# A change to a kernel

A Trainium2 kernel in raw Bass. Each change is traced through the code before it is run; then its result is given, and at the end why.

## The inputs

From the reference program:

~~~python
D_MODEL = 2048
BATCH = 1
SEQ = 512
DEPTH = 1
D_MIX = D_MODEL
HEAD_DIM = 64
RWKV_WIDTH = D_MIX // 2
FOX_WIDTH = D_MIX - RWKV_WIDTH
RWKV_HEADS = RWKV_WIDTH // HEAD_DIM
FOX_HEADS = FOX_WIDTH // HEAD_DIM
DECAY_LORA = max(32, int(round(1.8 * D_MODEL ** 0.5 / 32)) * 32)
ICLR_LORA = max(32, int(round(1.8 * D_MODEL ** 0.5 / 32)) * 32)
GATE_LORA = max(32, int(round(0.6 * D_MODEL ** 0.8 / 32)) * 32)
RWKV_COLS = 3 * RWKV_WIDTH + DECAY_LORA + ICLR_LORA + GATE_LORA
FOX_COLS = 3 * FOX_WIDTH + FOX_HEADS
N_IN = RWKV_COLS + FOX_COLS
D_FF = -(-(8 * D_MODEL) // (3 * 256)) * 256
PLE_DIM = 256
BLOCK_Q = 128
RMS_EPS = 1e-6
GN_EPS = 64e-5
kernel_name = "rwkv7_fox_hybrid_layer"
~~~

The reference program's inputs, by name, type and shape:

~~~text
x: float32 [1, 512, 2048]
p: float32 [1, 1, 512, 256]
attn_norm_g: float32 [1, 2048]
w_in: float32 [1, 2048, 6608]
shift_mu: float32 [1, 3520]
w0: float32 [1, 1024]
w2: float32 [1, 96, 1024]
a0: float32 [1, 1024]
a2: float32 [1, 96, 1024]
g2: float32 [1, 256, 1024]
k_k: float32 [1, 1024]
k_a: float32 [1, 1024]
r_k: float32 [1, 16, 64]
lnx_g: float32 [1, 1024]
lnx_b: float32 [1, 1024]
q_norm_g: float32 [1, 64]
k_norm_g: float32 [1, 64]
fgate_b: float32 [1, 16]
w_out: float32 [1, 2048, 2048]
ffn_norm_g: float32 [1, 2048]
w_gate: float32 [1, 2048, 5632]
w_up: float32 [1, 2048, 5632]
w_down: float32 [1, 5632, 2048]
ple_proj: float32 [1, 256, 2048]
ple_norm_g: float32 [1, 2048]
ple_gate_norm_g: float32 [1, 2048]
ple_gate_w: float32 [1, 2048, 2048]
ple_gate_b: float32 [1, 2048]
~~~

## The kernel

This version passes the check below. Parts that the changes do not touch are left out, as marked.

~~~python
import math
import concourse.bass as bass
from concourse import mybir
F32 = mybir.dt.float32
F32R = mybir.dt.float32r
BF16 = mybir.dt.bfloat16
U32 = mybir.dt.uint32
ALU = mybir.AluOpType
ACT = mybir.ActivationFunctionType
AX = mybir.AxisListType
P = 128
SEQ = 512
D_MODEL = 2048
KT = D_MODEL // P
HALF = KT // 2
TT = SEQ // P
HD = 64
GROUPS = 4
GH = 4
LORA = 96
LORA_SLABS = 4
GROUP_SLABS = 12
IN_SLABS = LORA_SLABS + GROUPS * GROUP_SLABS
OUT_SLABS = D_MODEL // P
D_FF = 5632
CHUNKS = 4
# ... lines 27 to 33 stand in the diff
PROJ_TILES = 8
N_GATE = N_PROJ + PROJ_SLABS
TILE_GATE = N_PROJ + PROJ_SLABS * PROJ_TILES
CH = 64
SB = 16
LEVELS = 2
# ... lines 40 to 45 stand in the diff
X_SLOTS, D_SLOTS = (42, 47), (44, 49)
CHAIN_SLOT, CHAIN_STEP = 52, 5
U_AT, STATE_AT = 2, 3
NORM_X, NORM_FFN, NORM_GATE, NORM_E = 1, 2, 3, 4
DECAY = math.exp(-0.5)
RMS_EPS, GN_EPS = 1e-6, 64e-5
C_ID, C_ONE, C_BLK, C_I64, C_MASK, C_LEVEL = 0, P, 2 * P, 3 * P, 3 * P + CH, 3 * P + 3 * CH
C_I16 = C_LEVEL + 2 * LEVELS * CH
C_COL = C_I16 + SB * SB
# ... lines 55 to 60 left out
NG_PAR = 10
# ... lines 62 to 64 left out
def layer(nc, d):
    sems = {}
    def S(name):
        if name not in sems:
            sems[name] = nc.alloc_semaphore(name)
        return sems[name]
# ... lines 71 to 80 left out
    y_dram = f32("y_scratch", [KT, P, SEQ]).ap()
# ... lines 82 to 84 left out
    at = [(nc.sbuf_base + 63) // 64 * 64]
    def sb(name, shape, dt=F32):
        size = math.prod(shape[1:]) * (2 if dt == BF16 else 4)
        t = nc.alloc_sbuf_tensor_at(name, shape, dt, offset=at[0])
        at[0] += (size + 31) // 32 * 32
        assert at[0] <= nc.sbuf_usable_end, (name, at[0], nc.sbuf_usable_end)
        return t
    raw = sb("raw", [P, 2, HALF * P])
    w_hi = sb("w_hi", [P, 4, HALF * P], F32R)
    w_lo = sb("w_lo", [P, 4, HALF * P], F32R)
# ... lines 95 to 101 left out
    in_hi = sb("in_hi", [P, KT, SEQ], F32R)
    in_lo = sb("in_lo", [P, KT, SEQ], F32R)
    shared = at[0]
    at[0] = first
# ... lines 106 to 113 left out
    assert at[0] <= shared
    at[0] = first
    e_t = sb("e_t", [P, KT, SEQ])
    acc_e = sb("acc_e", [P, SEQ])
    rstd_e = sb("rstd_e", [P, SEQ])
# ... lines 119 to 192 stand in the diff
        a, w = PAR[name]
        return par[:, a:a + w]
    def const(c, n=P):
        return consts[:, c:c + n]
    def repeated(c, width, count):
        return consts[:, c:c + width].unsqueeze(1).to_broadcast([P, count, width])
    ident = consts[:, C_I64:C_I64 + CH]
    CB_RMS, CB_GN, CB_KK = range(3)
    cb = lambda i: ccol[:, i:i + 1]
    raw_landed = [S("raw_landed_first_half"), S("raw_landed_second_half")]
    hi_ready, lo_ready, weights_used = S("hi_ready"), S("lo_ready"), S("weights_used")
    tile_evacuated = S("tile_evacuated")
    ring_slots = lambda n_par, half: 2 * n_par + half
# ... lines 206 to 212 stand in the diff
            act.wait_ge(raw_landed[half], 16 * (n + 1))
            after(act, weights_used, 2 * n + half - 3)
            nc.scalar.activation(w_hi[:, ring_slots(par2, half), 0:cols[half]], raw[:, half, 0:cols[half]],
                                 ACT.Copy).then_inc(hi_ready, 1)
    def subtract_slab(dve, n, par2, cols=(HALF * P, HALF * P), halves=(0, 1)):
        for half in halves:
            dve.wait_ge(hi_ready, 2 * n + half + 1)
            s = ring_slots(par2, half)
            nc.vector.tensor_tensor(w_lo[:, s, 0:cols[half]], raw[:, half, 0:cols[half]],
                                    w_hi[:, s, 0:cols[half]].bitcast(F32), ALU.subtract).then_inc(lo_ready, 1)
    def three_products(out, s, col, x_hi, x_lo, start, stop, between=()):
        w_h, w_l = w_hi[:, s, col:col + P], w_lo[:, s, col:col + P]
        nc.tensor.matmul(out, w_h, x_hi, start=start, stop=False, skip_group_check=True)
        for _ in between:
            pass
        nc.tensor.matmul(out, w_h, x_lo, start=False, stop=False, skip_group_check=True)
        return nc.tensor.matmul(out, w_l, x_hi, start=False, stop=stop, skip_group_check=True)
    def multiply_slab(pe, n, par2, x_hi, x_lo, kts=(HALF, HALF), side=None, input_ready=None):
        after(pe, tile_evacuated, n - 1)
        kt = 0
        for half in range(2):
            pe.wait_ge(lo_ready, 2 * n + half + 1)
            for k in range(kts[half]):
                burst = iter(side(kt) or ()) if side is not None else iter(())
                next(burst, None)
                if input_ready is not None:
                    input_ready(kt)
                last = three_products(psum[par2][:], ring_slots(par2, half), k * P, x_hi[:, kt, :], x_lo[:, kt, :],
                                      kt == 0, kt == sum(kts) - 1, burst)
                kt += 1
            last.then_inc(weights_used, 1)
# ... lines 244 to 249 left out
    def both_heads(out, weights, moving, start, stop, done=None):
        for h in range(2):
            ins = nc.tensor.matmul(out[hp(h)], weights[hp(h)], moving[hp(h)], start=start, stop=stop,
                                   skip_group_check=True)
# ... lines 254 to 256 left out
        ft, kind = s // 3, s % 3
# ... lines 258 to 291 left out
    def pe_fox_values(pe, g, ft):
        pe.wait_ge(tile_evacuated, LORA_SLABS + GROUP_SLABS * g + GROUP_SLABS - 1 + ft)
        for tt in range(TT):
            last = nc.tensor.transpose(aux[:, tok(tt)], u_t[:, 1 + tt * P:1 + (tt + 1) * P], const(C_ID))
        last.then_inc(S("fox_v_turned"), 1)
    def pe_fox_prep(pe, s, kt, g):
# ... lines 298 to 303 left out
        if c < 4:
# ... lines 305 to 309 left out
            nc.tensor.matmul(aux[:], const(C_BLK), t1[:], start=True, stop=True).then_inc(S("fox_sum_done"), 1)
# ... lines 311 to 313 left out
    mean_bank, var_bank, gate_bank = (b5, b6), (b7, b5), (b6, b7)
    def pe_finish(pe, s, kt, gp):
        if s != 0:
            return
        if kt in (1, 2):
            ft = kt - 1
            pe.wait_ge(S("Y_ready"), NC * gp + NC)
            nc.tensor.matmul(mean_bank[ft][:], const(C_BLK), AR[:, ft, 1, :], start=True, stop=True
                             ).then_inc(S("y_sum_done"), 1)
        if kt == 2:
            pe.wait_ge(S("fox_v_tok_ready"), 2 * gp + 1)
            pe_fox_values(pe, gp, 1)
# ... lines 326 to 332 stand in the diff
            if ft == 0:
                pe.wait_ge(S("g2_landed"), 16 * (gp + 1))
                pe.wait_ge(S("sig_g_ready"), 2)
                pe.wait_ge(S("y_centered"), 2 * gp + 2)
            else:
                pe.wait_ge(S("y_log_ready"), 2 * gp + 1)
            for k in range(2):
                last = nc.tensor.matmul(gate_bank[ft][:], g2_t[:, k, tok(ft)], sig_g[:, k, :], start=k == 0,
                                        stop=k == 1)
            last.then_inc(S("g_done"), 1)
    def attention_item(s, kt, part):
        st = KT * s + kt - ITEMS_START - PARTS[part]
        return st // ITEM_STEPS if st % ITEM_STEPS == 0 and 0 <= st < 4 * TT * ITEM_STEPS else None
    def pe_attention(pe, s, kt, gp):
        q = attention_item(s, kt, "scores")
        if q is not None:
            j, i = q // TT, q % TT
            if q == 0:
                pe.wait_ge(S("fox_qk_ready"), 4 * gp + 4)
# ... lines 352 to 358 left out
            nc.tensor.matmul(bank[:, tok(i)], id16[:, 0:P], id16[:, P:2 * P],
                             start=False, stop=True, skip_group_check=True).then_inc(S("scores_done"), 1)
        q = attention_item(s, kt, "turn")
        if q is not None:
# ... lines 363 to 370 left out
            for kb in range(i + 1):
                last = nc.tensor.transpose(pt_bank[q % 2][:, tok(kb)], probs[:, q % 2, tok(kb)], const(C_ID))
# ... lines 373 to 399 left out
        if st not in GRAM_SLOTS:
# ... lines 401 to 416 left out
        if st in X_SLOTS:
# ... lines 418 to 427 left out
        if st in D_SLOTS:
# ... lines 429 to 497 left out
    def act_rwkv_prep(act, s, kt, g):
        ft, kind = s // 3, s % 3
# ... lines 500 to 508 left out
        if kind == 0 and kt == 12:
# ... lines 510 to 516 left out
            nc.scalar.activation(st_scale[:, ft, 0:NC - 1], small[:, 0:NC - 1], ACT.Exp,
                                 scale=-DECAY).then_inc(S("decays_ready"), 1)
# ... lines 519 to 537 left out
    def act_fox_values(act, gf, ft):
        act.wait_ge(S("fox_v_turned"), gf + 1)
        nc.scalar.activation(fv_tok[:, :, tok(ft)], aux[:].rearrange("p (t c) -> p t c", t=TT), ACT.Copy
                             ).then_inc(S("fox_v_tok_ready"), 1)
    def act_fox_prep(act, s, kt, g):
# ... lines 543 to 545 left out
        if 0 <= c < 4 and kt == 2:
            act.wait_ge(tile_evacuated, LORA_SLABS + GROUP_SLABS * g + s)
            nc.scalar.activation(t1[:], u_t[:, 1:SEQ + 1], ACT.Square).then_inc(S("fox_square_ready"), 1)
        if 0 <= c < 4 and kt == 5:
# ... lines 550 to 553 left out
            nc.scalar.activation(t2[:], t2[:], ACT.Exp, scale=-0.5).then_inc(S("fox_rstd_ready"), 1)
        if c == 4 and kt == 5:
            act_fox_values(act, 2 * g, 0)
    def act_finish(act, s, kt, gp):
        if s != 0:
            return
        if kt == 2:
            act_fox_values(act, 2 * gp + 1, 1)
# ... lines 562 to 576 stand in the diff
        if q is not None:
            n = (q % TT + 1) * P
            act.wait_ge(S("max_ready"), 16 * gp + q + 1)
            if q >= 2:
                act.wait_ge(S("probs_turned"), 16 * gp + q - 1)
            nc.scalar.activation(probs[:, q % 2, 0:n], s_bank[q % 2][:, 0:n], ACT.Exp,
                                 bias=small[:, 8 + q % 2:9 + q % 2], accum_out=small[:, 10 + q % 2:11 + q % 2]
                                 ).then_inc(S("probs_ready"), 1)
        q = attention_item(s, kt, "turn")
        if q is not None:
            j, i = q // TT, q % TT
            n = (i + 1) * P
            act.wait_ge(S("probs_turned"), 16 * gp + q + 1)
            if i == 0 and j == 2:
                act.wait_ge(S("pv_done"), 4 * gp + j)
            nc.scalar.activation(probs_T[j % 2][:, 0:i + 1, tok(i)],
                                 pt_bank[q % 2][:, 0:n].rearrange("p (k c) -> p k c", c=P), ACT.Copy
                                 ).then_inc(S("probs_T_ready"), 1)
    by_chunk = lambda ap: ap.rearrange("p (f c) -> p f c", c=CH)
    def act_recurrence(act, s, kt, g):
        st = slot_of(s, kt)
        c, k = chain_step(st)
        if st in X_SLOTS:
            m = X_SLOTS.index(st)
            for half in range(2):
                act.wait_ge(S("X_done"), 2 * (4 * g + 2 * m + half + 1))
# ... lines 603 to 623 left out
        ft, kind = (s - 1) // 3, (s - 1) % 3
# ... lines 625 to 665 left out
        ft, kind = s // 3, s % 3
# ... lines 667 to 709 left out
    def dve_arrival_fox(dve, s, g):
        n = LORA_SLABS + GROUP_SLABS * g + s - 1
        c = s - 7
        if c >= 1:
            if c <= 4:
                dve.wait_ge(S("fox_qk_ready"), 4 * g + c)
        if c == 5:
            dve.wait_ge(S("fox_v_turned"), 2 * g + 1)
        evacuate(dve, n, (s - 1) % 2).then_inc(tile_evacuated, 1)
    def dve_fox_prep(dve, s, kt, g):
        c = s - 7
        if 0 <= c < 4 and kt == 6:
# ... lines 722 to 727 left out
            ins.then_inc(S("fox_qk_ready"), 1)
    def dve_finish(dve, s, kt, gp):
        if s != 0:
            return
        if kt in (1, 2):
            ft = kt - 1
            dve.wait_ge(S("y_sum_done"), 2 * gp + ft + 1)
            nc.vector.scalar_tensor_tensor(out=AR[:, ft, 1, :], in0=mean_bank[ft][:], scalar=-1.0 / HD,
                                           in1=AR[:, ft, 1, :], op0=ALU.mult, op1=ALU.add
                                           ).then_inc(S("y_centered"), 1)
# ... lines 738 to 747 stand in the diff
                                           ).then_inc(S("y_plus_bonus"), 1)
        if kt in (8, 11):
            ft = (kt - 8) // 3
            dve.wait_ge(S("g_done"), 2 * gp + ft + 1)
            dve.wait_ge(S("y_plus_bonus"), 2 * gp + ft + 1)
            nc.vector.tensor_tensor(AR[:, ft, 1, :], AR[:, ft, 1, :], gate_bank[ft][:], ALU.mult
                                    ).then_inc(S("y_rwkv_ready"), 1)
    def dve_attention(dve, s, kt, gp):
        q = attention_item(s, kt, "scores")
        if q is not None:
            dve.wait_ge(S("scores_done"), 16 * gp + q + 1)
            nc.vector.tensor_reduce(small[:, 8 + q % 2:9 + q % 2], s_bank[q % 2][:, 0:(q % TT + 1) * P], AX.X,
                                    ALU.max, negate=True).then_inc(S("max_ready"), 1)
        q = attention_item(s, kt, "scale")
        if q is not None:
            dve.wait_ge(S("probs_ready"), 16 * gp + q + 1)
            nc.vector.reciprocal(small[:, 12 + q % 2:13 + q % 2], small[:, 10 + q % 2:11 + q % 2]
                                 ).then_inc(S("rsum_ready"), 1)
        q = attention_item(s, kt, "values")
        if q is not None and q % (2 * TT) == 2 * TT - 1:
            j = q // TT
            dve.wait_ge(S("pv_done"), 4 * gp + j + 1)
            if j == 1:
                dve.wait_ge(S("o_stored"), 32 * gp + 1)
            nc.vector.tensor_copy(o_t[:, j // 2, :], b7[:]).then_inc(S("o_ready"), 1)
# ... lines 773 to 776 left out
        st = slot_of(s, kt)
# ... lines 778 to 809 left out
        if st in D_SLOTS:
# ... lines 811 to 860 left out
        st = slot_of(s, kt)
        if st < NC // 2:
            pool_clear(pool, NC // 2 + st, g)
        if st in (4, 5):
# ... lines 865 to 922 left out
    def pool_arrival_lora(pool, m):
        pool.wait_ge(tile_evacuated, m + 1)
        nc.gpsimd.tensor_tensor(t1[:], u_t[:, 0:SEQ], u_t[:, 1:SEQ + 1], ALU.subtract).then_inc(S("shift_ready"), 1)
    def hn_steps(gain):
        def on_act(act, o, tile, idx, norm):
            act.wait_ge(tile_evacuated, tile + 1)
# ... lines 929 to 932 left out
            nc.scalar.activation(sq_s[:], h_t[:, o, :], ACT.Square).then_inc(S("h_squared"), 1)
# ... lines 934 to 938 left out
        def on_pool(pool, idx):
            pool.wait_ge(S("h_squared"), idx + 1)
            nc.gpsimd.tensor_tensor(acc_h[:], acc_h[:], sq_s[:], ALU.add).then_inc(S("h_summed"), 1)
# ... lines 942 to 945 left out
    gate_slab_cols = (HALF * P, HALF * P)
    down_cols = tuple(k * P for k in DOWN_HALVES)
    def pairs(eng, count, body):
        with eng.Fori(0, count - 1) as i:
            body(i, False)
        body(count - 1, True)
    def group_loop(eng, group):
# ... lines 953 to 970 stand in the diff
    with nc.Block() as block:
        @block.sync
        def _(sp):
            sp.dma_start(par[:], d["params"]).then_inc(S("par_landed"), 16)
            x_quarter = lambda i: d["xT"][4 * i:4 * i + 4].rearrange("k p t -> p k t")
            for i in range(4):
                if i < 2:
                    sp.dma_start(raw[:, i, :], d["w_mix"][0][:, i * HALF * P:(i + 1) * HALF * P]
                                 ).then_inc(raw_landed[i], 16)
                sp.dma_start(x_raw[:, 4 * i:4 * i + 4, :], x_quarter(i)).then_inc(S(f"input_landed_{i}"), 16)
            load_slab(sp, 1, d["w_mix"][1])
            sp.dma_start(ones[:], d["consts"][:, C_ONE:C_ONE + P]).then_inc(S("ones_landed"), 16)
            sp.dma_start(ccol[:], d["consts"][:, C_COL:C_COL + 8]).then_inc(S("ones_landed"), 16)
            sp.dma_start(consts[:], d["consts"]).then_inc(S("consts_landed"), 16)
            sp.dma_start(id16[:], d["id16"]).then_inc(S("consts_landed"), 16)
            def load_params(g):
                sp.dma_start(g_par[:], d["g_params"][g]).then_inc(S("g_par_landed"), 16)
# ... lines 988 to 991 left out
            sp.wait_ge(S("in_ready"), KT)
# ... lines 993 to 1011 left out
            def take_blocks(g):
                sp.wait_ge(S("M_ready"), NC * g + NC)
                for hb in range(P // SB):
                    rows, cols = slice(SB * hb, SB * hb + SB), slice(SB * hb % CH, SB * hb % CH + SB)
# ... lines 1016 to 1019 left out
            def return_blocks(g):
# ... lines 1021 to 1026 left out
                for hb in range(P // SB):
                    rows, cols = slice(SB * hb, SB * hb + SB), slice(SB * hb % CH, SB * hb % CH + SB)
                    sp.dma_start(VT_t[rows, :, cols], solved_dram[hb].rearrange("w i r c -> r (w i) c")
                                 ).then_inc(S("solved_landed"), 16)
            def group(g, gp):
                for s in range(GROUP_SLABS):
# ... lines 1033 to 1045 left out
                    if s == 6:
                        sp.dma_start(g2_t[:], d["g2"][g]).then_inc(S("g2_landed"), 16)
                        sp.wait_ge(S("c_stored"), 32)
                        sp.wait_ge(S("aug_ones_ready"), 2)
                        cg = bass.ds(GH * g, GH) if gp is not None else slice(0, GH)
                        sp.dma_start(q_aug[HD + 1:HD + 2, :, :], c_dram[0:1, cg, :]).then_inc(S("c_rows_landed"), 16)
                        sp.dma_start(k_aug[HD:HD + 1, :, :], c_dram[1:2, cg, :]).then_inc(S("c_rows_landed"), 16)
                    if s == 7:
                        return_blocks(g)
            group_loop(sp, group)
            sp.wait_ge(weights_used, 2 * N_OUT)
# ... lines 1057 to 1071 stand in the diff
            sp.dma_start(p_raw[:], d["pT"]).then_inc(S("p_landed"), 16)
            with sp.Fori(2, 2 * CF) as i:
                load_slab(sp, N_FFN + i, d["w_gu"][i])
            with sp.Fori(0, OUT_SLABS) as o:
                load_slab(sp, down_base(0) + o, d["w_down"][o], down_cols)
            with sp.Fori(1, CHUNKS) as c:
                with sp.Fori(0, 2 * CF) as i:
# ... lines 1079 to 1086 left out
        def _(pe):
            for n in range(LORA_SLABS):
                multiply_slab(pe, n, n % 2, in_hi, in_lo,
                              input_ready=(lambda kt: pe.wait_ge(S("in_ready"), kt + 1)) if n == 0 else None)
                if n == 1:
# ... lines 1092 to 1095 left out
                    for i in range(2):
                        last = nc.tensor.matmul(aux[:], ones[:], acc_x[:, i, :], start=i == 0, stop=i == 1,
                                                skip_group_check=True)
                    last.then_inc(S("norm_summed"), 1)
            def group(g, gp):
                for s in range(GROUP_SLABS):
                    def side(kt):
                        if s < 6:
                            if gp is not None:
                                pe_attention(pe, s, kt, gp)
                                pe_finish(pe, s, kt, gp)
                            yield from pe_rwkv_prep(pe, s, kt, g)
                        else:
                            yield from pe_fox_prep(pe, s, kt, g)
# ... lines 1110 to 1141 stand in the diff
                        if first and j == 0:
                            pe.wait_ge(S("hn_ready"), kt + 1)
                        if first and j == 0 and kt == 15:
                            pe.wait_ge(S("h_summed"), KT + 1)
                            nc.tensor.matmul(aux[:], ones[:], acc_h[:], start=True, stop=True,
                                             skip_group_check=True).then_inc(S("norm_summed"), 1)
                    multiply_slab(pe, ffn_base(c) + 2 * i + j, j, hn_hi, hn_lo, side=side)
            def down(c):
                with pe.Fori(0, OUT_SLABS // 2) as i:
                    for j in range(2):
                        def side(kt):
                            if j == 0 and kt == 0:
                                pe.wait_ge(S("low_part_ready"), 2 + CF * c + DOWN_HALVES[0])
                            if j == 0 and kt == DOWN_HALVES[0]:
                                pe.wait_ge(S("low_part_ready"), 2 + CF * c + CF)
# ... lines 1157 to 1166 left out
            for u in range(PROJ_SLABS):
                for r in range(PROJ_TILES):
# ... lines 1169 to 1172 left out
                    for k in range(2):
                        last = three_products(psum[tile % 2][:], ring_slots(u % 2, r // 4), ((r % 4) * 2 + k) * P,
# ... lines 1175 to 1180 left out
            def gate_slab(o, j, first):
                def side(kt):
                    if first and kt == 15:
                        pe.wait_ge(S("e_summed"), KT)
                        pe.wait_ge(S("norm_ready"), NORM_GATE)
                        nc.tensor.matmul(aux[:], ones[:], acc_e[:], start=True, stop=True,
                                         skip_group_check=True).then_inc(S("norm_summed"), 1)
# ... lines 1188 to 1196 left out
        def _(act):
# ... lines 1198 to 1211 left out
            def rstd(dst, norm):
# ... lines 1213 to 1216 left out
                nc.scalar.activation(dst[:], dst[:], ACT.Exp, scale=-0.5).then_inc(S("norm_ready"), 1)
# ... lines 1218 to 1223 left out
            def group(g, gp):
                for s in range(GROUP_SLABS):
                    if s == 0 and gp is None:
                        act_arrival_lora(act, LORA_SLABS - 1)
                    for kt in range(KT):
                        if s < 6:
                            if gp is not None:
                                act_attention(act, s, kt, gp)
                                act_finish(act, s, kt, gp)
                            act_rwkv_prep(act, s, kt, g)
                        else:
                            act_fox_prep(act, s, kt, g)
                            act_recurrence(act, s, kt, g)
# ... lines 1237 to 1266 stand in the diff
                    n = ffn_base(c) + 2 * i + j
                    round_slab(act, n + 2, j, down_cols if last else gate_slab_cols)
                    t = CF * c + i
                    if j == 0:
                        act.wait_ge(tile_evacuated, n + 1)
                        nc.scalar.activation(silu_s[:], gate_s[:], ACT.Silu).then_inc(S("silu_ready"), 1)
                    else:
                        act.wait_ge(S("act_product_ready"), t + 1)
                        nc.scalar.activation(act_hi[:, i, :], up_s[:], ACT.Copy).then_inc(S("act_hi_ready"), 1)
# ... lines 1276 to 1282 left out
            for k in range(2):
                nc.scalar.activation(p_hi[:, k, :], p_raw[:, k, :], ACT.Copy).then_inc(S("p_hi_ready"), 1)
# ... lines 1285 to 1289 left out
            for u in range(PROJ_SLABS):
                for r in range(PROJ_TILES):
                    t = PROJ_TILES * u + r
                    act.wait_ge(tile_evacuated, N_PROJ + t + 1)
# ... lines 1294 to 1314 left out
        def _(dve):
# ... lines 1316 to 1345 left out
            def group(g, gp):
                for s in range(GROUP_SLABS):
# ... lines 1348 to 1356 left out
                    for kt in range(KT):
                        if s < 6:
                            if gp is not None:
                                dve_attention(dve, s, kt, gp)
                                dve_finish(dve, s, kt, gp)
                            dve_rwkv_prep(dve, s, kt, g)
                            cut_next_slab(s, kt, g)
                        else:
                            cut_next_slab(s, kt, g)
                            dve_fox_prep(dve, s, kt, g)
# ... lines 1367 to 1401 stand in the diff
                    n = ffn_base(c) + 2 * i + j
                    subtract_slab(dve, n + 2, j, down_cols if last else gate_slab_cols)
                    t = CF * c + i
                    dve.wait_ge(weights_used, 2 * n + 2)
                    if j == 0:
                        nc.vector.tensor_tensor(gate_s[:], psum[0][:], rstd_h[:], ALU.mult
                                                ).then_inc(tile_evacuated, 1)
                    else:
                        dve.wait_ge(S("low_part_ready"), 2 + t)
                        nc.vector.tensor_tensor(up_s[:], psum[1][:], rstd_h[:], ALU.mult
                                                ).then_inc(tile_evacuated, 1)
                        dve.wait_ge(tile_evacuated, n + 1)
# ... lines 1414 to 1419 left out
            def down_pair(c, i, last, final):
                for j in range(2):
                    o, n = 2 * i + j, down_base(c) + 2 * i + j
                    next_cols = gate_slab_cols if last else down_cols
# ... lines 1424 to 1473 left out
        def _(pool):
# ... lines 1475 to 1528 left out
            with pool.Fori(0, OUT_SLABS) as o:
                pool.wait_ge(S("out_ready"), o + 1)
                pool.dma_start(d["out"][o], h_t[:, o, :]).then_inc(S("out_stored"), 16)
            pool.wait_ge(S("out_stored"), 16 * OUT_SLABS)
def tiles(w):
    k, n = w.shape
    return w.reshape(k // P, P, n // P, P).transpose(2, 1, 0, 3).reshape(n // P, P, k)
def columns(v):
    return v.reshape(-1, P).T
def kernel(x, p, attn_norm_g, w_in, shift_mu, w0, w2, a0, a2, g2, k_k, k_a, r_k, lnx_g, lnx_b, q_norm_g,
# ... lines 1539 to 1543 left out
    A = lambda v: np.asarray(v)[0]
# ... lines 1545 to 1549 left out
    z = lambda *s: np.zeros(s, np.float32)
    parts = [wi[:, lora0:lora0 + LORA], wi[:, f0:f0 + 16], z(D_MODEL, P - LORA - 16),
             wi[:, lora0 + LORA:lora0 + 2 * LORA], z(D_MODEL, P - LORA), wi[:, lora0 + 2 * LORA:fox0]]
    for g in range(GROUPS):
        for ft in range(2):
            c = P * (2 * g + ft)
            parts += [wi[:, RW + c:RW + c + P], wi[:, c:c + P], wi[:, 2 * RW + c:2 * RW + c + P]]
# ... lines 1557 to 1563 stand in the diff
        PROJ_SLABS, P, D_MODEL)
    par = z(P, N_PAR)
    put = lambda name, v: par.__setitem__((slice(None), slice(PAR[name][0], PAR[name][0] + v.shape[1])), v)
    for name, v in (("attn_g", attn_norm_g), ("ffn_g", ffn_norm_g), ("gate_g", ple_gate_norm_g),
                    ("ple_g", ple_norm_g), ("gate_b", ple_gate_b)):
        put(name, columns(A(v)))
# ... lines 1570 to 1590 left out
    consts = np.concatenate([m.astype(np.float32) for m in mats] + [col], 1)
    import ml_dtypes
    id16 = np.concatenate([(i == j).astype(np.float32), np.where(j > i, np.float32(-1e30), np.float32(0))], 1
# ... lines 1594 to 1596 left out
        "w_mix": w_mix, "w_gu": gu, "w_down": down, "ple_proj": proj, "ple_gate": tiles(A(ple_gate_w)),
# ... lines 1598 to 1610 left out
~~~

## The check

Each version is built for the chip and then run in the instruction-level simulator with its race detector on. The run must end, and the outputs must be finite and agree with the reference within bounds. A version can fail by a data race, a semaphore race, a deadlock, NaN or inf, wrong values, a read of memory that it has not written, or a refusal by the build. The simulator fills memory that was never written with NaN and refuses most reads of bytes that still belong to an earlier tile. The race detector takes semaphore waits and drains, with what follows from them, as order. Queue order serves between TensorE's matmuls and transposes, except in the row-tile case below; on another engine it does not order a compute instruction's write after an earlier compute instruction's read, whatever the distance. It also counts as data races, when nothing orders them, two engines on one PSUM bank and 32-partition quadrant, reads included; two matmuls from different row tiles of one tiling mode into one bank and quadrant; and two Pool instructions in which different Q7 cores both read or both write the same 16 partitions, the cores being counted from each operand's start partition. A wait on an engine's compute instruction covers its earlier compute instructions. Most reads of SBUF or PSUM bytes last written under another tensor's name are refused, padding included.

## Change 1, to the kernel above

~~~diff
--- before.py
+++ after.py
@@ -27,7 +27,12 @@
 CF = D_FF // P // CHUNKS
 DOWN_HALVES = (6, CF - 6)
 N_OUT = IN_SLABS
-N_FFN = N_OUT + OUT_SLABS
+EARLY, LATE = 12, KT - 12
+EARLY_COLS, LATE_COLS = (EARLY // 2 * P,) * 2, (LATE // 2 * P,) * 2
+N_LATE = N_OUT + OUT_SLABS
+N_FFN = N_LATE + OUT_SLABS
+TAIL_SLABS = 6
+TAIL_SLOTS = EARLY * (2 + TAIL_SLABS)
 CHUNK_SLABS = 2 * CF + OUT_SLABS
 N_PROJ = N_FFN + CHUNKS * CHUNK_SLABS
 PROJ_SLABS = 2
@@ -40,6 +45,7 @@
 NC = SEQ // CH
 ROUND_AT, SUBTRACT_AT = ((0, 8), (0, 3)), ((0, 8), (2, 4))
 ITEMS_START, ITEM_STEPS = 5, 5
+TAIL_TILES = [*range(6), *range(8, 14), 6, 7, 14, 15]
 PARTS = {"scores": 0, "exp": 1, "scale": 2, "turn": 7, "values": 9}
 GRAM_SLOTS = (1, 3, 5, 7)
 SOLVE_SLOT, SOLVE_RATE = 19, 2
@@ -119,74 +125,79 @@
     sq_e = sb("sq_e", [P, 2, SEQ])
     assert at[0] - first <= 2 * CF * SEQ * 4
     at[0] = shared
+    sq_s = sb("sq_s", [P, SEQ])
     h_t = sb("h_t", [P, KT, SEQ])
+    after_residual = at[0]
     hn_hi = sb("hn_hi", [P, KT, SEQ], F32R)
     hn_lo = sb("hn_lo", [P, KT, SEQ], F32R)
-    sq_s = sb("sq_s", [P, SEQ])
     acc_h = sb("acc_h", [P, SEQ])
     rstd_h = sb("rstd_h", [P, SEQ])
     at[0] = shared
-    consts = sb("consts", [P, C_COL + 8])
-    id16 = sb("id16", [P, 2 * P], BF16)
-    rstd_x = sb("rstd_x", [P, SEQ])
     tanh_w = sb("tanh_w", [P, SEQ])
     xa_t = sb("xa_t", [P, SEQ])
-    sig_g = sb("sig_g", [P, 2, SEQ])
-    work = at[0]
-    x_raw = sb("x_raw", [P, KT, SEQ])
-    sqx = sb("sqx", [P, 4, SEQ])
-    at[0] = work
-    g_par = sb("g_par", [P, 2, NG_PAR])
+    rstd_x = sb("rstd_x", [P, SEQ])
     w2a2 = sb("w2a2", [P, 2, 2 * P])
-    g2_t = sb("g2_t", [P, 2, 2 * P])
     u_t = sb("u_t", [P, SEQ + 1])
     t1 = sb("t1", [P, SEQ])
     t2 = sb("t2", [P, SEQ])
-    AR = sb("AR", [P, 2, 2, SEQ])
     B_t = sb("B_t", [P, 2, SEQ])
     K_t = sb("K_t", [P, 2, SEQ])
-    bonus = sb("bonus", [P, 2, SEQ])
     v_st = sb("v_st", [P, NC, 2, HD])
-    st_scale = sb("st_scale", [P, 2, NC])
-    ln_par = sb("ln_par", [P, 2, 2])
-    mid = sb("mid", [P, NC])
-    q_aug = sb("q_aug", [P, GH, SEQ])
-    k_aug = sb("k_aug", [P, GH, SEQ])
-    fv_tok = sb("fv_tok", [P, TT, 2 * P])
-    small = sb("small", [P, 64])
-    o_t = sb("o_t", [P, 2, SEQ])
     overlay = at[0]
     sg_t = sb("sg_t", [P, SEQ])
     a_t = sb("a_t", [P, SEQ])
     d_t = sb("d_t", [P, SEQ])
     pi_t = sb("pi_t", [P, SEQ])
+    last_keys = at[0]
+    assert last_keys >= after_residual
+    probs_T = [sb("probs_T_even", [P, TT, SEQ])]
+    after_keys = at[0]
+    at[0] = last_keys
     cf = sb("cf", [P, 2, SEQ])
     at[0] = overlay
     acc_x = sb("acc_x", [P, 2, SEQ])
     at[0] = overlay
     M_t = sb("M_t", [P, NC, 2, 2, 2 * CH])
-    after_keys = at[0]
-    at[0] = overlay + 4 * 4 * SEQ
-    probs_T = [sb("probs_T_even", [P, TT, SEQ])]
     assert at[0] == after_keys
     probs = sb("probs", [P, 2, SEQ])
     probs_T.append(sb("probs_T_odd", [P, TT, SEQ]))
+    after_probs = at[0]
     at[0] = after_keys
     VT_t = sb("VT_t", [P, 4 * NC, CH])
     V_t, T_t = VT_t[:, 0:2 * NC, :], VT_t[:, 2 * NC:4 * NC, :]
-    levels_at = at[0] - 4 * 2 * NC * CH
-    blocks_at = at[0]
     X_t = sb("X_t", [P, 2 * NC, CH])
-    at[0] = blocks_at
+    assert at[0] == after_probs
+    at[0] = after_keys + 4 * 4 * NC * CH
     solved = sb("solved", [P, 2, SB, SB])
     block_t = sb("block_t", [P, SB, SB])
     outer_t = sb("outer_t", [P, SB * SB // 4])
-    at[0] = levels_at
+    at[0] = after_keys + 4 * 2 * NC * CH
     state = sb("state", [P, 2, 2, HD])
     carried = sb("carried", [P, 2, HD])
     bk_tok = sb("bk_tok", [P, 2, 2, HD])
     R0_t = sb("R0_t", [P, 2, HD])
     U_t = sb("U_t", [P, 2, HD])
+    at[0] = after_keys
+    x_raw = sb("x_raw", [P, KT, SEQ])
+    sqx = sb("sqx", [P, 4, SEQ])
+    after_start = at[0]
+    at[0] = after_probs
+    q_aug = sb("q_aug", [P, GH, SEQ])
+    k_aug = sb("k_aug", [P, GH, SEQ])
+    AR = sb("AR", [P, 2, 2, SEQ])
+    bonus = sb("bonus", [P, 2, SEQ])
+    assert at[0] >= after_start
+    fv_tok = sb("fv_tok", [P, TT, 2 * P])
+    o_t = sb("o_t", [P, 2, SEQ])
+    sig_g = sb("sig_g", [P, 2, SEQ])
+    g2_t = sb("g2_t", [P, 2, 2 * P])
+    consts = sb("consts", [P, C_COL + 8])
+    id16 = sb("id16", [P, 2 * P], BF16)
+    g_par = sb("g_par", [P, 2, NG_PAR])
+    st_scale = sb("st_scale", [P, 2, NC])
+    ln_par = sb("ln_par", [P, 2, 2])
+    mid = sb("mid", [P, NC])
+    small = sb("small", [P, 64])
     psum = [nc.alloc_psum_tensor(f"bank{i}", [P, SEQ], F32) for i in range(8)]
     aux, b3, b4, b5, b6, b7 = psum[2:]
     def gain_of(name):
@@ -206,7 +217,7 @@
     def load_slab(sp, n, src, cols=(HALF * P, HALF * P), start=0):
         for half in range(2):
             after(sp, lo_ready, 2 * n + half - 1)
-            sp.dma_start(raw[:, half, 0:cols[half]], src[:, sum(cols[:half]):sum(cols[:half + 1])]
+            sp.dma_start(raw[:, half, 0:cols[half]], src[:, start + sum(cols[:half]):start + sum(cols[:half + 1])]
                          ).then_inc(raw_landed[half], 16)
     def round_slab(act, n, par2, cols=(HALF * P, HALF * P), halves=(0, 1)):
         for half in halves:
@@ -326,7 +337,7 @@
         if kt in (4, 5):
             ft = kt - 4
             pe.wait_ge(S("y_squared"), 2 * gp + ft + 1)
-            nc.tensor.matmul(var_bank[ft][:], const(C_BLK), (t1, t2)[ft][:], start=True, stop=True
+            nc.tensor.matmul(var_bank[ft][:], const(C_BLK), AR[:, ft, 0, :], start=True, stop=True
                              ).then_inc(S("y_var_done"), 1)
         if kt in (7, 9):
             ft = (kt - 7) // 2
@@ -562,15 +573,15 @@
         if kt in (2, 3):
             ft = kt - 2
             act.wait_ge(S("y_centered"), 2 * gp + ft + 1)
-            nc.scalar.activation((t1, t2)[ft][:], AR[:, ft, 1, :], ACT.Square).then_inc(S("y_squared"), 1)
+            nc.scalar.activation(AR[:, ft, 0, :], AR[:, ft, 1, :], ACT.Square).then_inc(S("y_squared"), 1)
         if kt == 6:
             for ft in range(2):
                 act.wait_ge(S("y_var_done"), 2 * gp + ft + 1)
-                nc.scalar.activation((t1, t2)[ft][:], var_bank[ft][:], ACT.Ln, scale=1.0 / HD, bias=cb(CB_GN)
+                nc.scalar.activation(AR[:, ft, 0, :], var_bank[ft][:], ACT.Ln, scale=1.0 / HD, bias=cb(CB_GN)
                                      ).then_inc(S("y_log_ready"), 1)
             for ft in range(2):
                 act.wait_ge(S("y_log_ready"), 2 * gp + ft + 1)
-                nc.scalar.activation((t1, t2)[ft][:], (t1, t2)[ft][:], ACT.Exp, scale=-0.5
+                nc.scalar.activation(AR[:, ft, 0, :], AR[:, ft, 0, :], ACT.Exp, scale=-0.5
                                      ).then_inc(S("y_rstd_ready"), 1)
     def act_attention(act, s, kt, gp):
         q = attention_item(s, kt, "exp")
@@ -738,10 +749,10 @@
         if kt in (7, 10):
             ft = (kt - 7) // 3
             f = 2 * gp + ft
-            rs = (t1, t2)[ft]
             dve.wait_ge(S("y_rstd_ready"), f + 1)
             nc.vector.scalar_tensor_tensor(out=AR[:, ft, 1, :], in0=AR[:, ft, 1, :], scalar=ln_par[:, ft, 0:1],
-                                           in1=rs[:], op0=ALU.mult, op1=ALU.mult).then_inc(S("y_normed"), 1)
+                                           in1=AR[:, ft, 0, :], op0=ALU.mult, op1=ALU.mult
+                                           ).then_inc(S("y_normed"), 1)
             dve.wait_ge(S("y_normed"), f + 1)
             nc.vector.scalar_tensor_tensor(out=AR[:, ft, 1, :], in0=AR[:, ft, 1, :], scalar=ln_par[:, ft, 1:2],
                                            in1=bonus[:, ft, :], op0=ALU.add, op1=ALU.add
@@ -953,18 +964,13 @@
         group(0, None)
         with eng.Fori(0, GROUPS - 1) as i:
             group(i + 1, i)
-    TAIL_TILES = [*range(6), *range(8, 14), 6, 7, 14, 15]
-    cut_step = lambda i: 12 + 3 * i + 6 * (i == KT - 2) if i < KT - 1 else KT * 6
-    cut_at = {cut_step(i): i for i in range(KT)}
-    multiplied_at = {cut_step(i) + 5: i for i in range(KT - 1)}
-    fox_tiles = KT - 2
-    def tail_source(kt):
-        if kt in (6, 7):
-            return AR[:, kt - 6, 1, :]
-        return o_t[:, kt - fox_tiles, :] if kt >= fox_tiles else in_lo[:, kt, :].bitcast(F32)
-    def tail_steps(each):
-        for st in range(6 * KT + 1):
-            each(st, st // KT, st % KT)
+    y_at = lambda i: TAIL_TILES[i]
+    def tail_source(i):
+        if i in (12, 13):
+            return AR[:, i - 12, 1, :]
+        return o_t[:, i - 14, :] if i >= 14 else in_lo[:, i, :].bitcast(F32)
+    cut_at = {2 * i: i for i in range(EARLY)} | {26: 12, 28: 13, 54: 14, TAIL_SLOTS - 1: 15}
+    tail_slab_at = lambda st: divmod(st - 2 * EARLY, EARLY) if st >= 2 * EARLY else (None, None)
     slab_of = lambda g, s: LORA_SLABS + GROUP_SLABS * g + s
     ffn_base = lambda c: N_FFN + CHUNK_SLABS * c
     down_base = lambda c: N_FFN + CHUNK_SLABS * c + 2 * CF
@@ -1057,15 +1063,20 @@
             sp.wait_ge(S("y_rwkv_stored"), 32 * (GROUPS - 1))
             sp.wait_ge(S("o_stored"), 32 * (GROUPS - 1) + 1)
             for i in range(4):
-                kt = TAIL_TILES[3 * i]
-                sp.dma_start(in_lo[:, kt:kt + 3, :].bitcast(F32), y_dram[kt:kt + 3].rearrange("k p t -> p k t")
+                sp.dma_start(in_lo[:, 3 * i:3 * i + 3, :].bitcast(F32),
+                             y_dram[y_at(3 * i):y_at(3 * i) + 3].rearrange("k p t -> p k t")
                              ).then_inc(S(f"y_landed_{i}"), 16)
-            load_slab(sp, N_OUT + 2, d["w_mix"][N_OUT + 2])
-            sp.wait_ge(S("in_ready"), 2 * KT)
+            sp.wait_ge(tile_evacuated, N_OUT)
+            sp.wait_ge(S("fox_qk_ready"), 4 * GROUPS)
+            sp.wait_ge(S("fox_v_turned"), 2 * GROUPS)
+            sp.wait_ge(S("Y_ready"), NC * GROUPS)
             for i in range(4):
                 sp.dma_start(h_t[:, 4 * i:4 * i + 4, :], x_quarter(i)).then_inc(S(f"input_landed_{i}"), 16)
-            with sp.Fori(1, OUT_SLABS - 2) as o:
-                load_slab(sp, N_OUT + 2 + o, d["w_mix"][N_OUT + 2 + o])
+                load_slab(sp, N_OUT + 2 + i, d["w_mix"][N_OUT + 2 + i], EARLY_COLS)
+            with sp.Fori(4, OUT_SLABS - 2) as o:
+                load_slab(sp, N_OUT + 2 + o, d["w_mix"][N_OUT + 2 + o], EARLY_COLS)
+            with sp.Fori(0, OUT_SLABS) as o:
+                load_slab(sp, N_LATE + o, d["w_mix"][N_OUT + o], LATE_COLS, EARLY * P)
             with sp.Fori(0, 2) as i:
                 load_slab(sp, N_FFN + i, d["w_gu"][i])
             sp.wait_ge(weights_used, 2 * N_FFN)
@@ -1110,32 +1121,34 @@
                             yield from pe_recurrence(pe, s, kt, g)
                     multiply_slab(pe, slab_of(g, s), s % 2, in_hi, in_lo, side=side)
             group_loop(pe, group)
-            def tail(st, s, kt):
-                pe_attention(pe, s, kt, GROUPS - 1)
-                pe_finish(pe, s, kt, GROUPS - 1)
-                if st in multiplied_at:
-                    i = multiplied_at[st]
-                    if i == 0:
+            def tail(st):
+                pe_attention(pe, st // KT, st % KT, GROUPS - 1)
+                pe_finish(pe, st // KT, st % KT, GROUPS - 1)
+            for i in range(EARLY):
+                for j in range(2):
+                    tail(2 * i + j)
+                    if i == j == 0:
                         pe.wait_ge(tile_evacuated, N_OUT)
                         pe.wait_ge(lo_ready, 2 * N_OUT + 4)
                     pe.wait_ge(S("in_ready"), KT + i + 1)
-                    k = TAIL_TILES[i]
-                    for j in range(2):
-                        three_products(psum[j][:], ring_slots(j, k // HALF), k % HALF * P, in_hi[:, k, :],
-                                       in_lo[:, k, :], i == 0, False)
-            tail_steps(tail)
+                    last = three_products(psum[j][:], ring_slots(j, i // HALF), i % HALF * P, in_hi[:, i, :],
+                                          in_lo[:, i, :], i == 0, i == EARLY - 1)
+                    if (i, j) == (HALF - 1, 0):
+                        last.then_inc(weights_used, 1)
+                    if i == EARLY - 1:
+                        last.then_inc(weights_used, 1 + j)
+            for m in range(TAIL_SLABS):
+                def side(kt):
+                    tail(EARLY * (2 + m) + kt)
+                multiply_slab(pe, N_OUT + 2 + m, m % 2, in_hi, in_lo, kts=(EARLY // 2, EARLY // 2), side=side)
+            with pe.Fori((2 + TAIL_SLABS) // 2, OUT_SLABS // 2) as i:
+                for j in range(2):
+                    multiply_slab(pe, N_OUT + 2 * i + j, j, in_hi, in_lo, kts=(EARLY // 2, EARLY // 2))
             pe.wait_ge(S("in_ready"), 2 * KT)
-            for j in range(2):
-                s, k = ring_slots(j, 1), KT - 1
-                w_h, w_l = (w[:, s, k % HALF * P:(k % HALF + 1) * P] for w in (w_hi, w_lo))
-                nc.tensor.matmul(psum[j][:], w_h, in_hi[:, k, :], start=False, stop=False, skip_group_check=True)
-                nc.tensor.matmul(psum[j][:], w_h, in_lo[:, k, :], start=False, stop=False, skip_group_check=True
-                                 ).then_inc(weights_used, 1)
-                nc.tensor.matmul(psum[j][:], w_l, in_hi[:, k, :], start=False, stop=True, skip_group_check=True
-                                 ).then_inc(weights_used, 1)
-            with pe.Fori(1, OUT_SLABS // 2) as i:
+            with pe.Fori(0, OUT_SLABS // 2) as i:
                 for j in range(2):
-                    multiply_slab(pe, N_OUT + 2 * i + j, j, in_hi, in_lo)
+                    multiply_slab(pe, N_LATE + 2 * i + j, j, in_hi[:, EARLY:KT, :], in_lo[:, EARLY:KT, :],
+                                  kts=(LATE // 2, LATE // 2))
             def gate_up_pair(c, i, first):
                 for j in range(2):
                     def side(kt):
@@ -1237,30 +1250,42 @@
                         if kt in ROUND_AT[s < 6]:
                             round_slab(act, slab_of(g, s) + 1, (s + 1) % 2, halves=(ROUND_AT[s < 6].index(kt),))
             group_loop(act, group)
-            def tail(st, s, kt):
-                act_attention(act, s, kt, GROUPS - 1)
-                act_finish(act, s, kt, GROUPS - 1)
+            for st in range(TAIL_SLOTS):
+                act_attention(act, st // KT, st % KT, GROUPS - 1)
+                act_finish(act, st // KT, st % KT, GROUPS - 1)
                 if st in (1, 3):
                     round_slab(act, N_OUT + 1, 1, halves=(st // 2,))
                 if st in cut_at:
                     i = cut_at[st]
-                    k = TAIL_TILES[i]
-                    if i < 12:
+                    if i < EARLY:
                         act.wait_ge(S(f"y_landed_{i // 3}"), 16)
-                    elif k < HALF:
+                    elif i < 14:
                         act.wait_ge(S("y_rwkv_ready"), 2 * GROUPS)
                     else:
-                        act.wait_ge(S("o_ready"), 2 * (GROUPS - 1) + k - fox_tiles + 1)
+                        act.wait_ge(S("o_ready"), 2 * (GROUPS - 1) + i - 13)
                     if i == 0:
                         act.wait_ge(weights_used, 2 * N_OUT)
-                    nc.scalar.activation(in_hi[:, k, :], tail_source(k), ACT.Copy).then_inc(S("in_hi_ready"), 1)
-            tail_steps(tail)
-            def out_pair(i, last):
+                    nc.scalar.activation(in_hi[:, i, :], tail_source(i), ACT.Copy).then_inc(S("in_hi_ready"), 1)
+                if st == 17:
+                    round_slab(act, N_OUT + 2, 0, EARLY_COLS, halves=(0,))
+                m, kt = tail_slab_at(st)
+                if m == kt == 0:
+                    round_slab(act, N_OUT + 2, 0, EARLY_COLS, halves=(1,))
+                if m is not None and kt in (1, 6):
+                    round_slab(act, N_OUT + 3 + m, (m + 1) % 2, EARLY_COLS, halves=(kt // 6,))
+            round_slab(act, N_OUT + 3 + TAIL_SLABS, 1, EARLY_COLS)
+            def early_pair(i, last):
                 for j in range(2):
-                    n = N_OUT + 2 * i + j
-                    round_slab(act, n + 2, j)
+                    round_slab(act, N_OUT + 2 * i + j + 2, j, LATE_COLS if last else EARLY_COLS)
+            with act.Fori((2 + TAIL_SLABS) // 2, OUT_SLABS // 2 - 1) as i:
+                early_pair(i, False)
+            early_pair(OUT_SLABS // 2 - 1, True)
+            def late_pair(i, last):
+                for j in range(2):
+                    n = N_LATE + 2 * i + j
+                    round_slab(act, n + 2, j, gate_slab_cols if last else LATE_COLS)
                     ffn_norm[0](act, 2 * i + j, n, 2 * i + j, 1)
-            pairs(act, OUT_SLABS // 2, out_pair)
+            pairs(act, OUT_SLABS // 2, late_pair)
             rstd(rstd_h, NORM_FFN)
             def gate_up_pair(c, i, last):
                 for j in range(2):
@@ -1367,35 +1392,54 @@
                             dve_recurrence(dve, s, kt, g)
             group_loop(dve, group)
             dve_arrival_fox(dve, GROUP_SLABS, GROUPS - 1)
-            def tail(st, s, kt):
-                dve_attention(dve, s, kt, GROUPS - 1)
-                dve_finish(dve, s, kt, GROUPS - 1)
+            def add_to_residual(o, n, j):
+                dve.wait_ge(weights_used, 2 * n + 2)
+                nc.vector.tensor_tensor(h_t[:, o, :], h_t[:, o, :], psum[j][:], ALU.add).then_inc(tile_evacuated, 1)
+            for st in range(TAIL_SLOTS):
+                m, kt = tail_slab_at(st)
+                if kt == 0:
+                    for o in ((0, 1) if m == 0 else (m + 1,)):
+                        if o % 4 == 0:
+                            dve.wait_ge(S(f"input_landed_{o // 4}"), 32)
+                        add_to_residual(o, N_OUT + o, o % 2)
+                dve_attention(dve, st // KT, st % KT, GROUPS - 1)
+                dve_finish(dve, st // KT, st % KT, GROUPS - 1)
                 if st in (2, 4):
                     subtract_slab(dve, N_OUT + 1, 1, halves=(st // 2 - 1,))
                 if st in cut_at:
                     i = cut_at[st]
-                    k = TAIL_TILES[i]
                     dve.wait_ge(S("in_hi_ready"), KT + i + 1)
-                    nc.vector.tensor_tensor(in_lo[:, k, :], tail_source(k), in_hi[:, k, :].bitcast(F32), ALU.subtract
+                    nc.vector.tensor_tensor(in_lo[:, i, :], tail_source(i), in_hi[:, i, :].bitcast(F32), ALU.subtract
                                             ).then_inc(S("in_ready"), 1)
-            tail_steps(tail)
-            def add_to_residual(o, n, j):
-                dve.wait_ge(weights_used, 2 * n + 2)
-                nc.vector.tensor_tensor(h_t[:, o, :], h_t[:, o, :], psum[j][:], ALU.add).then_inc(tile_evacuated, 1)
-            def out_pair(i, last):
+                if st == 18:
+                    subtract_slab(dve, N_OUT + 2, 0, EARLY_COLS, halves=(0,))
+                if m == 0 and kt == 1:
+                    subtract_slab(dve, N_OUT + 2, 0, EARLY_COLS, halves=(1,))
+                if m is not None and kt in (2, 7):
+                    subtract_slab(dve, N_OUT + 3 + m, (m + 1) % 2, EARLY_COLS, halves=(kt // 7,))
+            for i in range((2 + TAIL_SLABS) // 4, 4):
+                dve.wait_ge(S(f"input_landed_{i}"), 32)
+            add_to_residual(1 + TAIL_SLABS, N_OUT + 1 + TAIL_SLABS, 1)
+            subtract_slab(dve, N_OUT + 3 + TAIL_SLABS, 1, EARLY_COLS)
+            def early_pair(i, last):
                 for j in range(2):
                     o, n = 2 * i + j, N_OUT + 2 * i + j
-                    subtract_slab(dve, n + 2, j, halves=(0,))
+                    next_cols = LATE_COLS if last else EARLY_COLS
+                    subtract_slab(dve, n + 2, j, next_cols, halves=(0,))
                     add_to_residual(o, n, j)
-                    subtract_slab(dve, n + 2, j, halves=(1,))
+                    subtract_slab(dve, n + 2, j, next_cols, halves=(1,))
+            with dve.Fori((2 + TAIL_SLABS) // 2, OUT_SLABS // 2 - 1) as i:
+                early_pair(i, False)
+            early_pair(OUT_SLABS // 2 - 1, True)
+            def late_pair(i, last):
+                for j in range(2):
+                    o, n = 2 * i + j, N_LATE + 2 * i + j
+                    next_cols = gate_slab_cols if last else LATE_COLS
+                    subtract_slab(dve, n + 2, j, next_cols, halves=(0,))
+                    add_to_residual(o, n, j)
+                    subtract_slab(dve, n + 2, j, next_cols, halves=(1,))
                     ffn_norm[1](dve, o, o)
-            dve.wait_ge(S("input_landed_0"), 32)
-            out_pair(0, False)
-            for i in range(1, 4):
-                dve.wait_ge(S(f"input_landed_{i}"), 32)
-            with dve.Fori(1, OUT_SLABS // 2 - 1) as i:
-                out_pair(i, False)
-            out_pair(OUT_SLABS // 2 - 1, True)
+            pairs(dve, OUT_SLABS // 2, late_pair)
             dve.wait_ge(S("norm_ready"), NORM_FFN)
             def gate_up_pair(c, i, last):
                 for j in range(2):
@@ -1557,7 +1601,8 @@
         for kind in range(3):
             c = fox0 + RW * kind + 2 * P * g
             parts.append(wi[:, c:c + 2 * P])
-    w_mix = np.concatenate([tiles(np.concatenate(parts, 1)), tiles(A(w_out))])
+    w_tail = A(w_out).reshape(KT, P, D_MODEL)[TAIL_TILES].reshape(D_MODEL, D_MODEL)
+    w_mix = np.concatenate([tiles(np.concatenate(parts, 1)), tiles(w_tail)])
     gu = np.stack([tiles(A(w_gate)), tiles(A(w_up))], 1).reshape(2 * D_FF // P, P, D_MODEL)
     down = np.concatenate([tiles(A(w_down)[c * CF * P:(c + 1) * CF * P]) for c in range(CHUNKS)])
     proj = tiles(A(ple_proj)).reshape(PROJ_SLABS, PROJ_TILES, P, 2 * P).transpose(0, 2, 1, 3).reshape(
~~~

### Trace

1. The diff in order.
- Constants: EARLY=12, LATE=4, EARLY_COLS=(768,768), LATE_COLS=(256,256). N_OUT=52, N_LATE=68, N_FFN=84, TAIL_SLABS=6, TAIL_SLOTS=12*8=96. TAIL_TILES moves to the top.
- SBUF: sq_s moves before h_t. The working tensors are reordered so that h_t overlaps only early ones. New asserts.
- load_slab: `start` is now added to the source columns.
- pe_finish, act_finish, dve_finish: the variance scratch becomes AR[:, ft, 0, :] in place of t1/t2.
- tail_source, cut_at, tail_slab_at: indices are now positions in TAIL_TILES order.
- SP: y loads by position, four new waits, x reload, early slabs 54..67, late slabs 68..83.
- PE: slabs 52/53 interleaved with the tail slots, six more slabs with `side`, then loops; late pass over k tiles 12..15.
- ACT: cuts and rounds placed by slot; early and late pairs.
- DVE: likewise, with add_to_residual for both passes.
- Host: w_out rows permuted by TAIL_TILES.

2. Do the layout asserts hold? Bytes from `shared`: sq_s 2048 + h_t 32768 gives after_residual 34816. Then tanh_w, xa_t, rstd_x 6144; w2a2 to 8192; u_t (2052, padded to 2080) to 10272; t1, t2 to 14368; B_t, K_t to 22560; v_st to 26656 = overlay. Four 2048 tiles give last_keys 34848, above 34816. probs_T_even ends at 43040; M_t is 16384 from 26656, also 43040. probs and probs_T_odd end at 55328; VT_t 8192 + X_t 4096 from 43040 also give 55328. x_raw + sqx end at 84000; q_aug, k_aug, AR, bonus from 55328 add 28672, which is 84000. All asserts hold.

3. Does the total grow? After 84000: fv_tok, o_t, sig_g 12288, g2_t 2048, consts 1096*4=4384, id16 512, and the small tiles below 1 KiB (80+64+32+32+256). That ends near 103.7 thousand bytes. The residual set still ends at 34816+65536+4096=104448, the same sum as before the move. The build has space.

4. Host order against tile order: w_tail row block i is original block TAIL_TILES[i]. in_hi[:, i] comes from y_dram[y_at(3i)..+3], and TAIL_TILES 0-2, 3-5, 8-10, 11-13 are contiguous runs. Positions 12, 13 are tiles 6, 7 (AR); 14, 15 are o_t. The mapping agrees.

5. Do the attention parts fit 96 slots? The last "values" part is at 5+9+15*5=89. It fits.

6. weights_used in the interleaved pass: it stands at 104. Position (7,0) gives 105, (11,0) gives 106, (11,1) gives 108. Rounding slab 54 half 0 needs 2*54-3=105, half 1 needs 106, slab 55 needs 107 and 108. Slots 0 and 1 are free at those counts, and slots 2 and 3 at 108. Counting is consistent.

7. The new place of the wait on slab 53. The PE loop, for i=0, j=0:
`tail(2 * i + j)`
`if i == j == 0:`
`pe.wait_ge(tile_evacuated, N_OUT)`
`pe.wait_ge(lo_ready, 2 * N_OUT + 4)`
So PE performs slot 0, then waits for lo_ready >= 108, and only afterwards reaches `tail(1)`. In the old code this wait sat at slot cut_step(0)+5=17, after slots 0 to 16 of the finishing work had been issued.

8. Who brings lo_ready to 108? subtract_slab adds one per half. Slabs 0..52 give 106: the last group's s=11 cuts slab_of(3,11)+1=52, seen on ACT as `round_slab(act, slab_of(g, s) + 1, ...)`. Slab 53 is cut only in the tail: `if st in (2, 4): subtract_slab(dve, N_OUT + 1, 1, halves=(st // 2 - 1,))`. So 107 comes at DVE slot 2 and 108 at DVE slot 4. The body of cut_next_slab is omitted, but subtract_slab's own wait for slab 53 is hi_ready >= 107, and ACT rounds slab 53 only in its tail.

9. Can DVE reach slot 4 while PE stands after slot 0? At slot 1 `dve_finish(dve, 0, 1, 3)` runs: kt in (1,2), ft=0, and `dve.wait_ge(S("y_sum_done"), 2 * gp + ft + 1)` needs 7. The increments come from pe_finish at kt 1 and 2, two per finished group. Groups 1, 2, 3 have finished gp=0, 1, 2, so the value is 6. The seventh is the matmul in pe_finish at kt==1, which is `tail(1)`. PE has not issued it. DVE therefore stops at slot 1, before both subtracts.

10. Could an attention or fox step release DVE otherwise? The first attention item starts at slot 5, and no other printed line increments y_sum_done. Slot 0 on DVE only cuts tile 0, which needs in_hi_ready 17 from ACT and is met. The wait at slot 1 is unconditional.

11. A second arm through ACT: rounds of slab 53 are at slots 1 and 3. Slot 1 gives hi_ready 107. At slot 2 `act_fox_values(act, 2 * gp + 1, 1)` waits for fox_v_turned >= 8, incremented by pe_fox_values in pe_finish at kt==2, i.e. `tail(2)`. ACT stops at slot 2, so hi_ready 108 never comes and DVE slot 4 would block even if slot 1 passed. PE waits for DVE, DVE for PE, ACT for PE: a closed ring, with SP also held at `S("fox_v_turned"), 2 * GROUPS`.

12. Might a race come earlier? Before the stall the changed accesses in the tail are the y loads into in_lo and the cut of position 0. ACT waits for y_landed_0 and weights_used 104 before writing in_hi; DVE's in_lo write follows in_hi_ready 17. Reloading h_t lies behind SP's fox_v_turned wait and is not reached. The moved sg_t/a_t/probs_T overlays keep their old overlap among themselves. x_raw now lies over VT_t, X_t, q_aug, k_aug, AR and bonus, all of which the groups write after x is consumed; the exact waits for q_aug's ones row are in omitted lines. Nothing printed shows a race there.

13. Later places, briefly: add_to_residual waits input_landed 32 for o%4==0, covering four tiles; late loads use start=1536 and columns 256 each, which end at 2048. Both are sound, though unreached.

14. Weighing: the ring in steps 7 to 11 holds on every schedule, since each engine runs its waits in program order and the slot loops are plain static code. The forecast is that the run stops at the start of the tail, with PE waiting for lo_ready 108.

Verdict before the run: it deadlocks (chance of passing: 3 in 100).

### Result

The version deadlocked.

~~~text
DeadlockException: Deadlock detected!
simulate(): machine quiescent with 32 timeline(s) still parked — deadlock:
  core 0 I-3972: parked on SemWait { wait: SyncWait { sync_type: semaphore, id: 103, ant_name: Some("lo_ready"), wait_mode: sem_ge_imm, wait_value: Some(108), wait_reg: None }, receive_overhead_ns: 12 }
  core 0 I-585: parked on SemWait { wait: SyncWait { sync_type: semaphore, id: 141, ant_name: Some("fox_v_turned"), wait_mode: sem_ge_imm, wait_value: Some(8), wait_reg: None }, receive_overhead_ns: 0 }
  core 0 I-6500: parked on SemWait { wait: SyncWait { sync_type: semaphore, id: 141, ant_name: Some("fox_v_turned"), wait_mode: sem_ge_imm, wait_value: Some(8), wait_reg: None }, receive_overhead_ns: 8 }
  core 0 I-8648: parked on SemWait { wait: SyncWait { sync_type: semaphore, id: 181, ant_name: Some("y_sum_done"), wait_mode: sem_ge_imm, wait_value: Some(7), wait_reg: None }, receive_overhead_ns: 7 }
[cut]
~~~

## Trying a fix

Steps 7 to 11 found this ring: PE parked at lo_ready 108, DVE at y_sum_done 7, ACT and SP at fox_v_turned 8; the list is cut. Slab 53 must be complete before slot 1 finishing work. Cutting it at slot 0 keeps the interleaved products.

~~~diff
--- before.py
+++ after.py
@@ -1254,6 +1254,6 @@
                 act_attention(act, st // KT, st % KT, GROUPS - 1)
                 act_finish(act, st // KT, st % KT, GROUPS - 1)
-                if st in (1, 3):
-                    round_slab(act, N_OUT + 1, 1, halves=(st // 2,))
+                if st == 0:
+                    round_slab(act, N_OUT + 1, 1)
                 if st in cut_at:
                     i = cut_at[st]
@@ -1405,6 +1405,6 @@
                 dve_attention(dve, st // KT, st % KT, GROUPS - 1)
                 dve_finish(dve, st // KT, st % KT, GROUPS - 1)
-                if st in (2, 4):
-                    subtract_slab(dve, N_OUT + 1, 1, halves=(st // 2 - 1,))
+                if st == 0:
+                    subtract_slab(dve, N_OUT + 1, 1)
                 if st in cut_at:
                     i = cut_at[st]
~~~

ACT needs weights_used 103 and 104, which the last group supplies, so hi_ready and lo_ready reach 108 without any finishing result. PE then issues slots 1 and 2. Later cuts wait only on PE work of the same or an earlier slot, and both late passes count consistently. The order of increments is unchanged. The remaining risk is a hidden race in the moved tensors or AR scratch, whose accesses are partly left out; a pass is more likely. Chance of passing: 77 in 100.

The patched version passed the check.

The pass confirms that both halves of slab 53 can be cut at slot 0 and that no second fault shows in the check; the patched version was not run on a chip. The patch cures the ring and keeps the interleaving, giving up only the spread over slots 1 to 4. "The order of increments is unchanged" is false across semaphores: lo_ready 107 and 108 now precede in_ready 17. "Both late passes" is also wrong: only the pass from `N_LATE` on is late, and the loop before it finishes the early pass. The forecast rests in part on left-out accesses, as it says, and they cannot be traced from the print.

## Why change 1 failed

The deciding rule comes from the code: each engine runs its waits in program order, so a wait may not stand ahead of work that its own supplier needs. In the old kernel PE met the wait for slab 53 in slot 17, after that slot's finishing work, when nothing in slots 1 to 4 was still owed. The Trainium skill's page on debugging hangs lists unsatisfiable semaphore waits as a cause, so a chip would hang too (not run).

The trace in hindsight. Steps 7 to 9 decided it, with step 11 adding the ACT arm. One number in step 7 is one slot short: "after slots 0 to 16 of the finishing work had been issued". The old `tail` calls `pe_attention` and `pe_finish` before testing `multiplied_at`, so slots 0 to 17 had been issued. Step 12 is wrong that x_raw lies over bonus: x_raw ends at 43040 + 32768 = 75808, inside AR, and it is sqx that covers the rest of AR and bonus, up to 84000. Step 3 lists g_par at 80 bytes, where the allocator takes 96; its total near 103.7 thousand still holds. The forecast is unaffected. The layout sums, 84000 and 104448, recount correctly. Steps 8 and 12 touched left-out lines: the body of `cut_next_slab`, which the printed 108 fits, and the waits around `q_aug`. The failing run stopped before step 13's loads; the patched version keeps those loads and the waits around `q_aug`, and passed.

To carry over. When a matmul stream is interleaved earlier with finishing work, take each wait that now stands between two finishing slots on PE and check that the engines supplying it can get there without the finishing matmuls PE has not yet issued.
